# A change to a kernel

A Trainium2 kernel in raw Bass. Each change is traced through the code before it is run; then its result is given, and at the end why.

## The inputs

From the reference program:

~~~python
D_MODEL = 1024
BATCH = 1
SEQ = 512
DEPTH = 2
HEAD_DIM = 64
N_HEADS_A = D_MODEL // HEAD_DIM
WIDTH_A = N_HEADS_A * HEAD_DIM
N_Q_HEADS_B = D_MODEL // HEAD_DIM
N_KV_HEADS_B = 4
GROUP_B = N_Q_HEADS_B // N_KV_HEADS_B
WIDTH_B = N_Q_HEADS_B * HEAD_DIM
KV_WIDTH_B = N_KV_HEADS_B * HEAD_DIM
WINDOW = 128
Q_BLOCK = 128
ROT_DIM = HEAD_DIM // 4
ROPE_THETA = 500000.0
EPS = 1e-6
N_A_LAYERS = DEPTH // 2
N_B_LAYERS = DEPTH - N_A_LAYERS
DEPTH_2 = 1
D_MIX = D_MODEL
HG_HEADS = 4
HG_DK = 128
HG_DV = 128
HG_WIDTH = HG_HEADS * HG_DV
HG_CHUNK = 64
SA_HEADS = 4
SA_HEAD_DIM = 64
SA_WIDTH = SA_HEADS * SA_HEAD_DIM
IDX_HEADS = 8
IDX_DIM = 32
IDX_TOPK_MAX = 256
IDX_TOPK_DIV = 4
CV_WIDTH = D_MIX - HG_WIDTH - SA_WIDTH
CV_WIDTH_FILTER = 31
D_FF = 4 * D_MODEL
N_MOD = 6
NEG_BIG = -1e30
TINY = 1e-30
D_IN = sum(IN_SIZES)
_drawn_inputs = setup_inputs
def setup_inputs(seed=0):
    out = dict(first_inputs(seed))
    for name, value in second_inputs(seed + 1).items():
        if name != "x":
            out[name + "_2"] = value
    return out
def setup_inputs(seed=0):
    import zlib
    import numpy as np
    out = dict(_drawn_inputs(seed))
    spreads = {}
    factors = {'norm_a_g': 7.429,
     'b_forget': 4.405,
     'qnorm_a_g': 8.0,
     'knorm_a_g': 8.0,
     'kv_norm_g': 8.0,
     'knorm_b_g': 8.0,
     'norm_b_g': 8.0,
     'qnorm_b_g': 8.0,
     'sinks': 64.0,
     'norm_mix_w_2': 31.368,
     'hg_onorm_w_2': 64.0,
     'cv_b_2': 200.0,
     'cv_ln_w_2': 200.0,
     'cv_ln_b_2': 200.0,
     'ada_b_2': 7.212,
     'norm_mlp_w_2': 8.0,
     'cv_w_2': 12.502,
     'mlp_w1_2': 7.846,
     'mlp_w2_2': 7.245}
    for name, (base, spread) in spreads.items():
        noise = np.random.default_rng([zlib.crc32(name.encode()), seed]).standard_normal(out[name].shape)
        drawn = base * np.exp(spread * noise) if base else spread * noise
        out[name] = __import__('jax').numpy.asarray(drawn.astype(out[name].dtype))
    for name, factor in factors.items():
        out[name] = (out[name] * factor).astype(out[name].dtype)
    return out
~~~

## The kernel

This version passes the check below. Parts that the changes do not touch are left out, as marked.

~~~python
import math
import numpy as np
import concourse.bass as bass
from concourse import mybir
from contextlib import ExitStack
D = 1024
SEQ = 512
P = 128
KT = D // P
NQ = SEQ // P
DH = 64
WIDTH_A = 1024
# ... lines 13 to 16 left out
NEG = -1e30
HUGE = 3e38
# ... lines 19 to 22 left out
VEC = {}
# ... lines 24 to 65 left out
def wait(eng, sem, value):
    if not isinstance(value, int) or value > 0:
        eng.wait_ge(sem, value)
# ... lines 69 to 73 left out
AFTER.update({"h_gT": ("a_sq0", 8), "h_a0": ("a_sq1", 8), "h_early": ("a_wide", 10), "h_raw1": ("a_raw1", 8), "h_raw2": ("a_vraw", 8), "h_raw3": ("b_zraw", 8),
              "h_vturn": ("a_vturn", 8), "h_v": ("a_v", 8), "h_sum": ("b_rsum", 8), "h_products": ("b_scores", 32),
              "h_aT": ("b_exps", 64), "h_x": ("b_pT", 32), "h_exp": ("b_share", 8),
              "h_o": ("b_o", 16), "h_k": ("b_cos", 8), "h_state": ("b_negmax", 16), "h_meansq": ("b_spread", 8),
# ... lines 78 to 81 left out
for _n, _key in enumerate(("a", "kv", "mix", "mlp", "f")):
# ... lines 83 to 86 left out
                  for x, counter in (("log", "f_ln"), ("rooted", "f_raw"), ("spread", "c_ready"))})
    AFTER.update({f"half_{_key}": ("bk_done", 2 + 2 * _by) for _ in range(1) if _n > 1})
for _n, _key in enumerate(("a", "kv", "b", "mix", "mlp", "f")):
    _by = max(_n - 3, 0)
    AFTER.update({f"{x}_{_key}": (f"norm_{x}", 8 * (max(_n - 2 * (x == "h32"), 0) + _by)) for x in ("h32", "hhi", "lo")})
AFTER.update({"piece_hi": ("x_here1", 16 - 28), "piece_sum": ("x_here2", 16 - 12), "piece_third": ("x_here3", 16 - 4),
              "piece_lo_v": ("pos_here", 16 - 12), "piece_lo_g": ("later_here", 32 - 16), "pair_here0": ("ca_stored", 16),
              "pair_here1": ("ik_here", 64), "f_sum": ("const_here", 64 - 16), "f_sum_hi": ("kd_here", 128 - 12),
              "f_sum_lo": ("iw_there", 1 - 12), "x_part": ("angles", 1 - 28), "product_done": ("c_stored", 16 - 28)})
class Link:
    def __init__(self, eng, sem):
        self.eng, self.sem, self.base, self.here, self.i, self.per = eng, sem, 0, 0, 0, 0
    def __call__(self, *instructions):
        for ins in instructions:
            ins.then_inc(self.sem, 1)
            self.here += 1
        self.eng.wait_ge(self.sem, self.i * self.per + (self.base + self.here))
def repeated(eng, turns, body, link=None, first=0):
    start = link.here if link else 0
    body(first)
    if turns - first > 1:
        if link:
            per = link.here - start
# ... lines 110 to 123 left out
def build(nc, a, out):
    f32, f32r, bf16, i32, u16 = (mybir.dt.float32, mybir.dt.float32r, mybir.dt.bfloat16, mybir.dt.int32,
                                 mybir.dt.uint16)
    ALU, ACT, AX = mybir.AluOpType, mybir.ActivationFunctionType, mybir.AxisListType
    ctx = ExitStack()
    with ctx:
        def sb(name, shape, dt=f32):
            return ctx.enter_context(nc.sbuf_tensor(name, shape, dt))
        sems = {}
        def sem(name):
            counter, base = AFTER.get(name, (name, 0))
            if counter not in sems:
                sems[counter] = ctx.enter_context(nc.semaphore(counter))
            return sems[counter]
# ... lines 138 to 141 left out
        xT = sb("xT", [P, KT, SEQ])
        hi1, lo1 = sb("hi1", [P, KT, SEQ], f32r), sb("lo1", [P, KT, SEQ], f32r)
        hi2, lo2 = sb("hi2", [P, KT, SEQ], f32r), sb("lo2", [P, KT, SEQ], f32r)
# ... lines 145 to 152 stand in the diff
        turnm = sb("turnm", [P, P])
        epsc = sb("epsc", [P, 1])
        vecT = sb("vecT", [P, N_VEC])
        sq = sb("sq", [P, 2, SEQ])
        rms = sb("rms", [P, 2, SEQ])
        stat = sb("stat", [P, 2, 8, 4])
        modT = sb("modT", [P, 48])
        gainm = sb("gainm", [P, 16])
        modsum = sb("modsum", [P, 48])
        cth = sb("cth", [P, KT])
        cact = sb("cact", [P, KT])
        iwp = sb("iwp", [P, NQ, 8])
        best = sb("best", [P, 2, 8])
        sa = sb("sa", [P, 2, 4, 2, NQ])
        bs = sb("bs", [P, 2, 6, 2, NQ])
        bq = sb("bq", [P, 2, 4, 2, NQ])
        negsink = sb("negsink", [P, 16])
        dec = sb("dec", [P, 2, NQ])
        level = sb("level", [P, 7, 64], mybir.dt.uint8)
        early_ctx = ExitStack()
        def early(name, shape, dt=f32):
            return early_ctx.enter_context(nc.sbuf_tensor(name, shape, dt))
        adaw = early("adaw", [P, 2, KT, P])
        scr = early("scr", [P, 4096])
        cs = early("cs", [P, 2, SEQ])
        rinv = early("rinv", [P, 2, SEQ])
        tmp = early("tmp", [P, 2, SEQ])
        qraw, kraw, vraw = early("qraw", [P, SEQ]), early("kraw", [P, SEQ]), early("vraw", [P, SEQ])
        zraw, th = early("zraw", [P, SEQ]), early("th", [P, SEQ])
        qkv = early("qkv", [P, 3 * SEQ])
# ... lines 183 to 189 stand in the diff
        sumH = sb("sumH", [P, 3, 4, 2 * P], f32r)
        sb("beside_copies", [P, D])
        pieceH, pieceL = sb("pieceH", [P, PIECES, 4, P], f32r), sb("pieceL", [P, PIECES, 4, P], f32r)
# ... lines 193 to 199 stand in the diff
        tapT = vecT[:, VEC["taps"]:VEC["taps"] + 62]
        invf = vecT[:, VEC["inv_freq"]:VEC["inv_freq"] + 1]
        cosb, sinb = cs[:, 0, :], cs[:, 1, :]
        logits = scr[:, 0:1280]
        probs = scr[:, 1280:2560]
        probsT = scr[:, 2560:3840]
        qn, kn = qkv[:, 0:SEQ], qkv[:, SEQ:2 * SEQ]
        vp = qkv[:, 2 * SEQ:3 * SEQ].rearrange("p (q c) -> p q c", q=NQ)
        fz = kd[0:16, :, :]
        c_dram = nc.dram_tensor("c_dram", [16, SEQ], f32).ap()
        ca_dram = nc.dram_tensor("ca_dram", [1, D], f32).ap()
        allowed = qkv[:, 0:SEQ]
        iqT = cs
        ik4 = qraw
# ... lines 214 to 223 stand in the diff
        sel = flat[:, 0:1280]
        sqT, skT, svT = cbias, kd[:, 0:2, :], [vraw[:, :], zraw[:, :]]
        svp = vb[:, :, :, :].rearrange("p a b c -> p (a b c)").rearrange("p (q d) -> p q d", q=NQ)
        ca, cb, cth2 = [rms[:, 1, :], rinv[:, 1, :]], tmp, sq
        TAPS = 30
        cx = scr[:, 3072:4096].rearrange("p (c s) -> p c s", c=2)
# ... lines 230 to 232 left out
        zsig, hmean = [scr[:, at:at + SEQ] for at in (1920, 2432)]
        csq = cbias
        hq = qkv[:, SEQ:2 * SEQ]
        keT = scr[:, 1408:1792].rearrange("p (c k) -> p c k", c=3)
# ... lines 237 to 243 left out
        S = [ctx.enter_context(nc.psum_tensor(f"S{n}", [P, SEQ], f32)) for n in range(2)]
        T = [ctx.enter_context(nc.psum_tensor(f"T{n}", [P, SEQ], f32)) for n in range(2)]
# ... lines 246 to 258 left out
        piece_lo_v, piece_lo_g = sem("piece_lo_v"), sem("piece_lo_g")
# ... lines 260 to 296 left out
        A_ROUND = [[(3, 0, 4 * P)], [(2, 0, 3 * P)], [(1, 0, 2 * P), (0, 2 * P, P)]]
        A_BLOCKS = [[(3, 0), (3, 1), (3, 2), (3, 3)], [(2, 0), (2, 1), (2, 2)], [(1, 0), (1, 1), (0, 0)]]
        def unit_a(m, j):
            return Unit(UA + j if m == 0 else UA - 1 + 4 * m + j)
# ... lines 301 to 306 stand in the diff
        def unit_z(n):
            return Unit(UB + (2 * n + 2 if n < 7 else 15))
        def raised(t):
            return kd[:, 2 - 2 * (t % 2), :], kd[:, 3 - 2 * (t % 2), :]
# ... lines 311 to 314 left out
        def power(m):
            return S[0][:, :] if m == 1 else S[1][:, POWER_AT[m]:POWER_AT[m] + SEQ // m]
        def half_of(p):
            bank = T[1][:, p * 256:p * 256 + 256] if p < 2 else [S[0], T[1]][p % 2][:, 0:256]
# ... lines 319 to 326 left out
        def _(sp):
# ... lines 328 to 346 left out
            sp.dma_start(posi[:, :], a["positions"].rearrange("(a s) -> a s", a=1).partition_broadcast(P)
                         ).then_inc(sem("pos_here"), 16)
            repeated(sp, 6, pair_a, first=1)
            def load_cactb(dst):
                sp.dma_start(dst, ca_dram.partition_broadcast(P)).then_inc(sem("cactb_here"), 16)
            sp.wait_ge(sem("ca_stored"), 16)
# ... lines 353 to 383 left out
            at = 2
# ... lines 385 to 420 left out
            def pair_split(q):
                sp.wait_ge(*mark("piece_sum", 3 * q + 3))
                sp.wait_ge(*mark("piece_lo_g", 4 * q + 4))
            def load_pair(q):
                for n in range(2):
                    here = w_here[n] if q % 2 else sem(f"pair_here{n}")
                    sp.dma_start(pair_home(q)[:, n], a["weights"][UL + 34 + 2 * (q - 4) + n].rearrange("p (k n) -> p k n", k=KT)
                                 ).then_inc(here, 16)
# ... lines 429 to 481 left out
        def _(pool):
# ... lines 483 to 488 left out
                                ALU.subtract).then_inc(w_lo, 1)
            def split_next(u):
                if u.n + AHEAD < NU:
# ... lines 492 to 497 stand in the diff
            for n in range(4):
                split_next(Unit(UKV, n))
# ... lines 500 to 554 left out
            def low_of(q, i, home):
                pool.wait_ge(*mark("piece_hi", 7 * q + i + 1))
                g.tensor_tensor(pieceL[:, piece(q, i)], home, pieceH[:, piece(q, i)].bitcast(f32), ALU.subtract).then_inc(piece_lo_g, 1)
            def third_sum(q):
                raw = pair_home(q)
                pair_raw(pool, q)
                wait(pool, *mark("piece_lo_g", 4 * q - 1))
# ... lines 562 to 605 left out
        mm = nc.tensor.matmul
        FIRST, SECOND = range(KT // 2), range(KT // 2, KT)
        v, s = nc.vector, nc.scalar
        def rsqrt_scalar(link, which, scale, taken, done, mean=None):
            mean = rms[:, which, :] if mean is None else mean
            link(s.activation(rinv[:, which, :], N[:, :], ACT.Ln, bias=epsc[:, 0:1], scale=scale))
            s.activation(mean, N[:, :], ACT.Identity, bias=epsc[:, 0:1], scale=scale).then_inc(taken, 1)
            link(s.activation(rinv[:, which, :], rinv[:, which, :], ACT.Exp, scale=-0.5))
            s.activation(sq[:, which, :], rinv[:, which, :], ACT.Square).then_inc(done, 1)
        def rsqrt_vector(link, which, mean=None, root=None):
# ... lines 616 to 624 left out
        def square(act, key, k, x_ready, before=0):
# ... lines 626 to 628 left out
            s.activation((T if key == "mlp" else S)[k % 2][:, :] if k < KT - 1 else sq[:, 1, :], xT[:, k, :], ACT.Square).then_inc(sem(f"sq_{key}"), 1)
        n_log, n_mean, n_half, n_root = [stat[:, 0, 4 + n, :] for n in range(4)]
        def norm_scalar(act, key):
            act.wait_ge(sem(f"total_{key}"), 1 + since(f"total_{key}"))
            s.activation(n_log, N[:, 0:NQ], ACT.Ln, bias=epsc[:, 0:1], scale=1.0 / D).then_inc(sem(f"log_{key}"), 1)
            act.wait_ge(sem(f"log_{key}"), 1 + since(f"log_{key}"))
            s.activation(n_log, n_log, ACT.Exp, scale=-0.5).then_inc(sem(f"root_{key}"), 1)
# ... lines 636 to 639 left out
        def norm_high(act, key, tiles=range(KT)):
            _, _, shift, H, L = NORMS[key]
            for k in tiles:
                act.wait_ge(sem(f"h32_{key}"), k + 1 + since(f"h32_{key}"))
                bias = 0.0 if shift is None else modT[:, shift + k:shift + k + 1]
                s.activation(H[:, k, :], row_home(key, k), ACT.Identity, bias=bias).then_inc(sem(f"hhi_{key}"), 1)
# ... lines 646 to 651 left out
        def half_square(act, key, n, h, x_ready, before=0):
            act.wait_ge(x_ready, before + n + 1 + 2 * h)
            s.activation(sq[:, n - 6, HALF[h]], xT[:, n, HALF[h]], ACT.Square).then_inc(sem(f"sq_{key}"), 1)
        def half_scalar(act, key, h):
            part = n_log[:, 2 * h:2 * h + 2]
            act.wait_ge(sem(f"total_{key}"), 1 + h + since(f"total_{key}"))
            s.activation(part, N[:, 2 * h:2 * h + 2], ACT.Ln, bias=epsc[:, 0:1], scale=1.0 / D).then_inc(sem(f"log_{key}"), 1)
            act.wait_ge(sem(f"log_{key}"), 1 + h + since(f"log_{key}"))
            s.activation(part, part, ACT.Exp, scale=-0.5).then_inc(sem(f"root_{key}"), 1)
        def last_squares(act, key, x_ready, before=0):
# ... lines 662 to 665 left out
        def scaled_high(act, key, k):
            table, gain, _, H, _ = NORMS[key]
            s.activation(H[:, k, :], xT[:, k, :], ACT.Copy, scale=table[:, gain + k:gain + k + 1]).then_inc(sem(f"hhi_{key}"), 1)
# ... lines 669 to 711 left out
        def half_root(dve, link, key, h):
            half, root, x, mean = [t[:, 2 * h:2 * h + 2] for t in (n_half, n_root, n_log, n_mean)]
# ... lines 714 to 735 left out
        def half_vector(dve, link, ph, unit, gate, key, between=None):
# ... lines 737 to 767 left out
        def last_units(pe, ua, ub, H, L, frees, key):
            def half(n, h, part=range(KT)):
                u = [ua, ub][n]
                if part[0] == 0 and h == 0:
                    pe.wait_ge(w_lo, u.n + 1)
                    pe.wait_ge(*frees[n])
                home = (LATE[key][n] if h else G[u.bank])[:, HALF[h]]
                for k in part:
                    whi, wlo = wH[:, u.slot, k, :], wL[:, u.slot, k, :]
                    mm(home, whi, H[:, k, HALF[h]], start=(k == 0), stop=False)
                    mm(home, whi, L[:, k, HALF[h]], start=False, stop=False)
                    last = mm(home, wlo, H[:, k, HALF[h]], start=False, stop=(k == KT - 1))
                if part[-1] == KT - 1:
                    last.then_inc(gemm_done if h else sem(f"half_{key}"), 1)
# ... lines 782 to 872 left out
        def silu_scalar_1(act, link, ph, n, z, th):
            link(s.activation(th, z, ACT.Abs))
            link(s.activation(th, th, ACT.Exp, scale=-1.0))
            s.activation(th, th, ACT.Ln, bias=1.0).then_inc(sem(f"{ph}_softplus"), 1)
# ... lines 877 to 880 left out
        def silu_scalar_2(act, ph, n, th):
            act.wait_ge(sem(f"{ph}_logsig"), n + 1 + since(f"{ph}_logsig"))
            s.activation(th, th, ACT.Exp).then_inc(sem(f"{ph}_sigmoid"), 1)
# ... lines 884 to 924 left out
        def gated_high(act, ph, t, H):
            act.wait_ge(sem(f"{ph}_gated"), t + 1 + since(f"{ph}_gated"))
            s.activation(H[:, bass.ds(t, 1), :], og[:, :].unsqueeze(1), ACT.Copy).then_inc(sem(f"{ph}_gated_hi"), 1)
# ... lines 928 to 955 left out
        def ada_block(dve, b, fresh=None, copy=cactb):
# ... lines 957 to 961 left out
            v.tensor_tensor_reduce(out=home, in0=home, in1=copy, scale=1.0, scalar=0.0,
                                   op0=ALU.mult, op1=ALU.add, accum_out=modsum[:, b.n:b.n + 1]).then_inc(sem("ada_summed"), 1)
        def scores_a(pe, n, r):
            pe.wait_ge(sem("a_qk"), 2 * n + 2)
            wait(pe, sem("a_logits"), 8 * n + 2 * r)
# ... lines 967 to 988 stand in the diff
            slot = ring[:, turn % 2 * 1024:turn % 2 * 1024 + 1024]
            done = 8 * n + 2 * r
            for h in range(2):
                for q, at, w in A_ROUND[r]:
                    done += 1
                    act.wait_ge(sem("a_logits"), done)
                    part = slot[:, h * 512 + at:h * 512 + at + w]
                    s.activation(part, part, ACT.Exp, bias=sa[:, n % 2, LOW, h, q:q + 1], scale=-1.0,
                                 accum_out=sa[:, n % 2, ASUM, h, q:q + 1]).then_inc(sem("a_exps"), 1)
        def turn_a(pe, n, r):
            turn = 3 * n + r
            slot = ring[:, turn % 2 * 1024:turn % 2 * 1024 + 1024]
            for h in range(2):
                pe.wait_ge(sem("a_exps"), 8 * n + 2 * r + (h + 1) * len(A_ROUND[r]))
                wait(pe, sem("a_pT_out"), 2 * turn + h - 1)
# ... lines 1004 to 1009 left out
        def take_turned_a(act, n, r):
            turn = 3 * n + r
            slot = ringT[:, turn % 2 * 1024:turn % 2 * 1024 + 1024]
            w = len(A_BLOCKS[r]) * P
            for h in range(2):
                act.wait_ge(sem("a_pT"), 2 * turn + h + 1)
                wait(act, sem("a_o"), turn - 1)
                s.activation(slot[:, h * 512:h * 512 + w], T[h][:, 0:w], ACT.Copy).then_inc(sem("a_pT_out"), 1)
        def mix_a(pe, n, r):
            turn = 3 * n + r
# ... lines 1020 to 1022 left out
            pe.wait_ge(sem("a_pT_out"), 2 * turn + 2)
# ... lines 1024 to 1028 left out
        def shares_a(dve, n):
            dve.wait_ge(sem("a_exps"), 8 * n + 8)
            v.reciprocal(sa[:, n % 2, ASHARE], sa[:, n % 2, ASUM]).then_inc(sem("a_share"), 1)
# ... lines 1032 to 1054 left out
        def scores_c(pe, k):
# ... lines 1056 to 1058 left out
            for i, (q, at, w) in enumerate(A_ROUND[r]):
                for h in range(2):
                    if i == 0 and k:
                        pe.wait_ge(sem("a_logits"), 64 + C_DONE[k - 1] + (h + 1) * (C_DONE[k] - C_DONE[k - 1]) // 2)
                    lo, hi = h * DH, (h + 1) * DH
                    last = mm(S[h][:, at:at + w], sqT[lo:hi, t, q * P:(q + 1) * P], skT[lo:hi, t, 0:w], start=(i == 0),
                              stop=(i == len(A_ROUND[r]) - 1))
                    if i == len(A_ROUND[r]) - 1:
                        last.then_inc(sem("a_scores"), 1)
        def logits_c(dve, k):
            t, r = C_TURNS[k]
            for h in range(2):
                dve.wait_ge(sem("a_scores"), 48 + 2 * k + h + 1)
                dve.wait_ge(sem("a_pT"), 45 + 2 * k + h)
                for q, at, w in A_ROUND[r]:
                    v.memset(sa[:, t, AFREE, h, q:q + 1], 0.0)
                    v.tensor_tensor_reduce(out=slot_c(k)[:, h * 512 + at:h * 512 + at + w], in0=S[h][:, at:at + w],
                                           in1=sel[:, A_AT[q]:A_AT[q] + w], scale=-1.0, scalar=HUGE, op0=ALU.add, op1=ALU.min,
                                           accum_out=sa[:, t, LOW, h, q:q + 1]).then_inc(sem("a_logits"), 1)
        def exps_c(act, k):
            t, r = C_TURNS[k]
            done = 64 + C_DONE[k]
            for h in range(2):
                for q, at, w in A_ROUND[r]:
# ... lines 1083 to 1085 left out
                    s.activation(part, part, ACT.Exp, bias=sa[:, t, LOW, h, q:q + 1], scale=-1.0,
                                 accum_out=sa[:, t, ASUM, h, q:q + 1]).then_inc(sem("a_exps"), 1)
        def turn_c(pe, k):
            t, r = C_TURNS[k]
            for h in range(2):
                pe.wait_ge(sem("a_exps"), 64 + C_DONE[k] + (h + 1) * len(A_ROUND[r]))
# ... lines 1092 to 1114 left out
        def shares_c(dve, t):
            dve.wait_ge(sem("a_exps"), 64 + C_DONE[5 + t])
            v.reciprocal(sa[:, t, ASHARE], sa[:, t, ASUM]).then_inc(sem("a_share"), 1)
# ... lines 1118 to 1142 left out
        def scale_a(dve, m, j):
# ... lines 1144 to 1147 left out
            v.tensor_tensor(dst[:, :], (S[0] if (m, j) == (0, 1) else G[u.bank])[:, :], root_a, ALU.mult).then_inc(sem(done), 1)
        def take_az(act, link, n):
            act.wait_ge(sem("a_zraw"), n + 1)
# ... lines 1151 to 1194 stand in the diff
                    s.activation(st[:, SINKE, h, :], st[:, NEGM, h, :], ACT.Exp, bias=sinkb[:, 2 * n + h:2 * n + h + 1]
                                 ).then_inc(sem("b_sinke"), 1)
        def shares_b(dve, link, n):
            st = bs[:, n % 2]
            dve.wait_ge(sem("b_sinke"), 2 * n + 2)
            link(v.tensor_tensor(st[:, TOTAL, :, :], st[:, SUM, :, :], st[:, SINKE, :, :], ALU.add))
            v.reciprocal(st[:, SHARE, :, :], st[:, TOTAL, :, :]).then_inc(sem("b_share"), 1)
        B_BLOCKS = [[(0, 0), (1, 0), (1, 1)], [(2, 1), (2, 2), (3, 2), (3, 3)]]
        def turn_b(pe, n, r, h):
# ... lines 1204 to 1210 stand in the diff
            for h in range(2):
                act.wait_ge(sem("b_pT"), 4 * n + 2 * r + h + 1)
                wait(act, sem("b_o"), 2 * n + r)
                s.activation(pbT[:, h * 512:h * 512 + w], T[h][:, 0:w], ACT.Copy).then_inc(sem("b_pT_out"), 1)
        def mix_b(pe, n, r):
# ... lines 1216 to 1218 left out
            for i, (q, kt) in enumerate(B_BLOCKS[r]):
                for h in range(2):
                    last = mm(O[h * DH:(h + 1) * DH, q * P:(q + 1) * P], vb[:, n // 2, kt, :],
                              pbT[:, h * 512 + i * P:h * 512 + (i + 1) * P], start=(q != kt or q == 0), stop=(q == kt))
# ... lines 1223 to 1260 left out
        def take_q(act, m):
# ... lines 1262 to 1266 left out
            s.activation(q_high, G[u.bank][:, :], ACT.Copy, scale=gains[:, 2:3]).then_inc(sem("b_raw"), 1)
        def root_scalar_q(act, link, m):
            st = bq[:, m % 2]
            if m == 0:
                act.wait_ge(sem("b_rsum"), 1)
            else:
                act.wait_ge(sem("b_pT"), 4 * (m - 1) + 2)
# ... lines 1274 to 1276 left out
            s.activation(st[:, SQUARE], st[:, ROOT], ACT.Square).then_inc(sem("b_root"), 1)
        def root_vector_q(dve, link, m):
            st = bq[:, m % 2]
# ... lines 1280 to 1294 left out
        def sin_q(dve, m):
# ... lines 1296 to 1300 left out
            wait(dve, sem("b_scores"), 4 * m)
            v.tensor_tensor(qn[:, :], tmp2[:, 0, :], tmp2[:, 1, :], ALU.add).then_inc(sem("b_q"), 1)
# ... lines 1303 to 1320 left out
        def _(pe):
# ... lines 1322 to 1367 left out
            pe.wait_ge(sem("const_here"), 16 * 4)
            norm_spread(pe, "a")
            gemm_a(0, 1, range(3, KT))
            sum_tensor(pe, "a", 0, 0, mark("meansq_a", 1))
            gemm_a(0, 2, FIRST)
            sum_tensor(pe, "a", 0, 1, mark("a_sum0_taken", 1))
            gemm_a(0, 2, SECOND)
            gemm_a(1, 0, range(2))
            turn_v(0)
            pe.wait_ge(sem("later_here"), 32)
            for n in range(8):
                more = n < 7
                if more:
                    gemm_a(n + 1, 0, FIRST if n else range(2, 4))
                scores_a(pe, n, 0)
                if more:
# ... lines 1384 to 1434 left out
            def spread_bk(n):
                pe.wait_ge(sem("bk_root"), 1)
                wait(pe, sem("bk_done"), n)
                for q in range(NQ):
                    for h in range(2):
                        at = 8 * n + 4 * h + q
# ... lines 1441 to 1534 left out
            def index_scores(first, last_):
                for n in range(first, last_):
                    q, lo = 1 + n // 8, 32 * (n % 4)
# ... lines 1538 to 1540 left out
                    mm(index_bank(n)[:, 0:(q + 1) * P], iqT[lo:lo + 32, n % 8 // 4, q * P:(q + 1) * P],
                       ik4[lo:lo + 32, 0:(q + 1) * P], start=True, stop=True, tile_position=(lo, 0)).then_inc(sem("i_scores"), 1)
# ... lines 1543 to 1575 left out
            def product(t, p):
# ... lines 1577 to 1587 left out
                for c in range(NQ):
# ... lines 1589 to 1591 left out
                    for b in range(2):
                        at = slice(c * P + 64 * b, c * P + 64 * b + 64)
# ... lines 1594 to 1664 left out
            def fill(t, k, part=range(KT // 2)):
                half = [4 * (k % 2) + n for n in part]
# ... lines 1667 to 1792 left out
            def product(q, i, home, moving, first, tiles=range(4)):
                at = piece(q, i)
# ... lines 1795 to 1805 left out
            def product_1(q):
                c, p = divmod(q, 4)
                pe.wait_ge(*mark("piece_lo_g", 4 * q + 1))
# ... lines 1809 to 1814 left out
            def product_5(q):
                c, p = divmod(q, 4)
                pe.wait_ge(*mark("piece_lo_v", 3 * q + 1))
# ... lines 1818 to 1821 left out
            def product_6(q, tiles=range(4)):
                c, p = divmod(q, 4)
                pe.wait_ge(*mark("piece_lo_v", 3 * q + 2))
# ... lines 1825 to 1827 left out
            def product_3(q, tiles=range(4)):
                c, p = divmod(q, 4)
                pe.wait_ge(*mark("piece_lo_v", 3 * q + 3))
# ... lines 1831 to 1833 left out
            def product_2(q):
                c, p = divmod(q, 4)
                pe.wait_ge(*mark("piece_lo_g", 4 * q + 2))
# ... lines 1837 to 1839 left out
            def product_7(q):
                c, p = divmod(q, 4)
                pe.wait_ge(*mark("piece_lo_g", 4 * q + 3))
# ... lines 1843 to 1845 left out
            def product_4(q):
                c, p = divmod(q, 4)
                pe.wait_ge(*mark("piece_lo_g", 4 * q + 4))
# ... lines 1849 to 1927 left out
            for q in (2, 3):
                last = nc.tensor.transpose(S[0][:, q * P:(q + 1) * P], n_root[:, q:q + 1].broadcast_to((P, P)), ident[:, :])
            last.then_inc(sem("end_spread"), 1)
        @block.scalar
        def _(act):
# ... lines 1933 to 1938 left out
            def split_next(u):
                if u.n + AHEAD < NU:
                    split_hi(Unit(u.n + AHEAD))
# ... lines 1942 to 1949 stand in the diff
                square(act, "a", k, sem(f"x_here{k // 2}"), x_here - k - 1)
            for k in range(KT):
                act.wait_ge(sem(f"x_here{k // 2}"), 16 if k > 1 else 32)
# ... lines 1953 to 1978 left out
            link(s.activation(fz[:, 1, :], fz[:, 0, :], ACT.Abs, bias=bfg[:, 0:1]))
            square_a(0, 0)
            link(s.activation(fz[:, 2, :], fz[:, 1, :], ACT.Exp, scale=-1.0))
            s.activation(fz[:, 3, :], fz[:, 2, :], ACT.Ln, bias=1.0).then_inc(sem("forget_ln"), 1)
# ... lines 1983 to 1986 left out
            act.dma_start(c_dram, fz[:, 3, :]).then_inc(sem("c_stored"), 16)
            silu_scalar_2(act, "c", 0, cth[:, :])
            root_scalar(act, link, "a", 0, 1)
            def load_c(n):
# ... lines 1991 to 1998 stand in the diff
            act.wait_ge(sem("c_silu"), 1)
            act.dma_start(ca_dram.rearrange("o (p k) -> p (o k)", p=P), cact[:, :]).then_inc(sem("ca_stored"), 16)
            for n in range(8):
# ... lines 2002 to 2050 left out
            def gained_bk(n):
                s.activation(tmp[:, n, :], [qraw, kraw][n][:, :], ACT.Copy, scale=gains[:, 3:4]).then_inc(sem("bk_gained"), 1)
# ... lines 2053 to 2060 left out
            s.activation(k_exp, N[:, 0:16], ACT.Ln, bias=epsc[:, 0:1], scale=1.0 / DH).then_inc(sem("bk_log"), 1)
            act.wait_ge(*mark("bk_log", 1))
            s.activation(k_exp, k_exp, ACT.Exp, scale=-0.5).then_inc(sem("bk_exp"), 1)
# ... lines 2064 to 2115 left out
            def raw(n):
# ... lines 2117 to 2123 left out
                s.activation(places[n][0], (N if n == 2 else G[u.bank])[:, :], ACT.Copy, scale=places[n][1]).then_inc(sem("i_raw"), 1)
# ... lines 2125 to 2132 left out
            def terms(first, last_):
                if first == 0:
                    act.wait_ge(sem("conv_in"), 2)
                    for k in range(2):
                        s.activation(cacc[:, k, :], cx[:, k, :], ACT.Identity, scale=tapT[:, 2 * TAPS + k:2 * TAPS + k + 1],
                                     bias=vecT[:, VEC["cv_b_2"] + k:VEC["cv_b_2"] + k + 1]).then_inc(sem("conv_term"), 1)
# ... lines 2139 to 2143 left out
            def relu_i(first, last_):
                for n in range(first, last_):
                    act.wait_ge(sem("i_scores"), n + 1)
                    bank = I_BANKS[n % 6][:, 0:(n // 8 + 2) * P]
                    s.activation(bank, bank, ACT.Relu, scale=IDX_SCALE).then_inc(sem("i_relu"), 1)
# ... lines 2149 to 2203 left out
            def factor(t):
# ... lines 2205 to 2209 left out
                s.activation(power(1), gl, ACT.Exp).then_inc(sem("h_exp"), 1)
# ... lines 2211 to 2221 left out
            def keys(t):
# ... lines 2223 to 2225 left out
                s.activation(raised(t)[1], klog, ACT.Exp, scale=-1.0).then_inc(sem("h_k"), 1)
# ... lines 2227 to 2368 left out
            def square_f(k, ready):
                if k == 1:
                    act.wait_ge(*mark("piece_lo_g", 4 * PAIRS - 1))
# ... lines 2372 to 2443 left out
            s.activation(end_root, S[0][:, HALF[1]], ACT.Copy).then_inc(sem("end_root"), 1)
        @block.vector
        def _(dve):
# ... lines 2447 to 2496 left out
            def angles(part):
                if part == 0:
                    dve.wait_ge(sem("pos_here"), 16)
# ... lines 2500 to 2505 left out
            def normed_a(m, which, src, dst):
                normed_vector(dve, link, "a", m, which, src, dst, which, mark("a_scores", 6 * m), sem("a_qk"))
# ... lines 2508 to 2514 left out
            dve.wait_ge(sem("const_here"), 16 * 4)
# ... lines 2516 to 2658 left out
            dve.wait_ge(sem("ada_summed"), ADA_OM)
            link(v.tensor_tensor(modT[:, 0:24], modsum[:, 0:24], vecT[:, 0:24], ALU.add))
            link(v.scalar_tensor_tensor(out=gainm[:, 0:8], in0=modT[:, 8:16], scalar=1.0,
# ... lines 2662 to 2668 stand in the diff
                            ALU.mult).then_inc(sem("iw_there"), 1)
            dve.wait_ge(sem("iw_there"), 1)
            v.tensor_copy(sel[:, 0:P], causal)
# ... lines 2672 to 2757 left out
            def joined(t, p):
# ... lines 2759 to 2765 left out
                v.copy_predicated(aT[:, :, :], mask.unsqueeze(1).broadcast_to((P, NQ, 64)), half_of(p)).then_inc(sem("h_aT"), 1)
# ... lines 2767 to 2915 left out
            def low_of(q, i):
                dve.wait_ge(*mark("piece_hi", 7 * q + i + 1))
                v.tensor_tensor(pieceL[:, piece(q, i)], second_bank if i == S2 else first_bank, pieceH[:, piece(q, i)].bitcast(f32),
                                ALU.subtract).then_inc(piece_lo_v, 1)
            def sum_1(q):
                raw = pair_home(q)
                pair_raw(dve, q)
                wait(dve, *mark("piece_lo_v", 3 * q))
# ... lines 2924 to 2927 left out
            def sum_4(q):
                dve.wait_ge(*mark("piece_lo_v", 3 * q + 1))
# ... lines 2930 to 3103 left out
def packed(inputs):
    f32 = np.float32
    half = lambda t: (np.ascontiguousarray(t, f32).view(np.uint32) >> 16).astype(np.uint16)
    rows = lambda t: np.asarray(t, f32).reshape(-1, P).T
    held = {"x": rows(inputs["x"][0].T.reshape(KT, P, SEQ).transpose(0, 2, 1)).reshape(P, KT, SEQ),
# ... lines 3109 to 3112 left out
    held["weights"] = weights
    held["ada"] = np.asarray(inputs["ada_w_2"][0]).T.reshape(48, P, KT, P).transpose(0, 1, 3, 2).reshape(48, P, D)
    vectors = np.zeros((P, N_VEC), f32)
# ... lines 3116 to 3119 left out
    for n, name in enumerate(["qnorm_a_g", "knorm_a_g", "qnorm_b_g", "knorm_b_g"]):
        vectors[:, VEC["gains"] + n] = np.tile(np.asarray(inputs[name]).reshape(DH), 2)
    vectors[:, VEC["sinks"]:VEC["sinks"] + 16] = np.asarray(inputs["sinks"]).reshape(1, 16)
    vectors[0:16, VEC["b_forget"]] = np.asarray(inputs["b_forget"]).reshape(16)
    for p in range(P):
        if p % DH < 16:
# ... lines 3126 to 3132 stand in the diff
        pair[h:h + DH, h:h + DH] = 1.0
        for r in range(8):
            turn[h + 8 + r, h + r] = -1.0
# ... lines 3136 to 3145 stand in the diff
    held["level"] = np.tile(np.stack(levels, 1), (2, 1, 1)).astype(np.uint8)
    return held
def kernel(**inputs):
    import numpy as np
# ... lines 3150 to 3153 left out
    for name, value in packed(inputs).items():
        value = np.ascontiguousarray(value)
# ... lines 3156 to 3161 left out
~~~

## The check

Each version is built for the chip and then run in the instruction-level simulator with its race detector on. The run must end, and the outputs must be finite and agree with the reference within bounds. A version can fail by a data race, a semaphore race, a deadlock, NaN or inf, wrong values, a read of memory that it has not written, or a refusal by the build. The simulator fills memory that was never written with NaN and refuses most reads of bytes that still belong to an earlier tile.

## Change 1, to the kernel above

~~~diff
--- before.py
+++ after.py
@@ -145,8 +145,7 @@
         w32 = sb("w32", [P, 2, KT, P])
         wH, wL = sb("wH", [P, SLOTS, KT, P], f32r), sb("wL", [P, SLOTS, KT, P], f32r)
         ident = sb("ident", [P, P])
-        identb = sb("identb", [P, P], bf16)
-        band = sb("band", [P, 3, P], bf16)
+        band = sb("band", [P, 2, P])
         ones = sb("ones", [P, P])
         pair1 = sb("pair1", [P, P])
         pair_r = sb("pair_r", [P, P], f32r)
@@ -183,7 +182,7 @@
         sg = early("sg", [P, SEQ])
         og = early("og", [P, SEQ])
         cbias = early("cbias", [P, 2, SEQ])
-        kd = early("kd", [P, 4, SEQ])
+        kd = early("kd", [P, 10, SEQ])
         vb = early("vb", [P, 4, NQ, DH])
         early_ctx.close()
         last_h, last_l = sb("last_h", [P, 4, 2 * P], f32r), sb("last_l", [P, 4, 2 * P], f32r)
@@ -193,7 +192,7 @@
         sumL = sb("sumL", [P, 3, 4, 2 * P], f32r)
         wp = sb("wp", [P, 2, KT, P])
         relu, later_half = sb("relu", [P, SEQ]), sb("later_half", [P, 2 * P])
-        causal = band[:, 0, :]
+        causal, band_row = band[:, 1, :], band[:, :, :].rearrange("p a k -> p (a k)")
         gains = vecT[:, VEC["gains"]:VEC["gains"] + 4]
         bfg = vecT[0:16, VEC["b_forget"]:VEC["b_forget"] + 1]
         sinkb = vecT[:, VEC["sinks"]:VEC["sinks"] + 16]
@@ -214,10 +213,10 @@
         flat = adaw[:, :, :, :].rearrange("p a k n -> p (a k n)")
         adab = flat.rearrange("p (b k) -> p b k", b=2)
         cactb, cactb_a = scr[:, 3072:4096], cbias[:, :, :].rearrange("p a s -> p (a s)")
-        pb, pbT = scr[:, 1024:2048], scr[:, 2048:3072]
+        pbs, pbT = [scr[:, 1024:2048], kd[:, 5:7, :].rearrange("p a s -> p (a s)")], scr[:, 2048:3072]
         ring, ringT = scr[:, 0:2048], scr[:, 2048:4096]
         LOW, ASUM, ASHARE, AFREE = range(4)
-        TOP, NEGM, SUM, SINKE, TOTAL, SHARE = range(6)
+        LEAST, NEGM, SUM, SINKE, TOTAL, SHARE = range(6)
         MEAN, SQUARE, ROOT, MINUS = range(4)
         bk = bq[:, :, :, :, :].rearrange("p a b h q -> p (a b h q)")
         k_exp, k_mean, k_half, k_root = [bk[:, 16 * n:16 * n + 16] for n in range(4)]
@@ -301,6 +300,19 @@
         def unit_az(n):
             return Unit(UA + (4 * n + 6 if n < 7 else 31))
         AT_AT = [0, 512, 896, 1152]
+        BIAS_AT = [896, 1024, 512, 0]
+        def bias_a(n):
+            return kd[:, 5 * (n % 2):5 * (n % 2) + 5, :].rearrange("p a s -> p (a s)").rearrange("p (h c) -> p h c", h=2)
+        def mask_bias(pool, n):
+            g, bias = nc.gpsimd, bias_a(n)
+            masked = causal.unsqueeze(1).broadcast_to((P, 2, P))
+            pool.wait_ge(sem(f"c_here{n % 2}"), 16 * (n // 2 + 1))
+            g.tensor_tensor(bias[:, :, 384:512], bias[:, :, 384:512], masked, ALU.add).then_inc(sem("a_bias"), 1)
+            pool.wait_ge(sem(f"c_again{n % 2}"), 16 * (n // 2 + 1))
+            g.tensor_tensor(bias[:, :, 768:896], bias[:, :, 768:896], masked, ALU.add).then_inc(sem("a_bias"), 1)
+            g.tensor_copy(bias[:, :, 1024:1152], bias[:, :, 0:128])
+            g.tensor_tensor(bias[:, :, 1152:1280], bias[:, :, 128:256], masked, ALU.add)
+            g.tensor_tensor(bias[:, :, 896:1024], bias[:, :, 0:128], masked, ALU.add).then_inc(sem("a_bias"), 1)
         B_ROUND = [[(0, 0, P), (1, P, 2 * P)], [(2, 0, 2 * P), (3, 2 * P, 2 * P)]]
         def unit_q(m):
             return Unit(UB + max(2 * m - 1, 0))
@@ -492,6 +504,9 @@
                     split_lo(Unit(u.n + AHEAD))
             pool.wait_ge(w_lo, AHEAD)
             split_next(Unit(0))
+            pool.wait_ge(sem("const_here"), 16 * 4)
+            for n in range(8):
+                mask_bias(pool, n)
             pool.wait_ge(w_lo, UA + AHEAD + 32)
             for n in range(8):
                 split_next(Unit(UOA, n))
@@ -967,22 +982,21 @@
             for i, (q, at, w) in enumerate(A_ROUND[r]):
                 for h in range(2):
                     lo, hi = h * DH, (h + 1) * DH
-                    mm(S[h][:, at:at + w], qn[lo:hi, q * P:(q + 1) * P], kn[lo:hi, 0:w], start=(i == 0), stop=False)
-            for h in range(2):
-                for i, (q, at, w) in enumerate(A_ROUND[r]):
-                    last = mm(S[h][:, at + w - P:at + w], identb[:, :], causal, start=False, stop=(i == len(A_ROUND[r]) - 1))
-                last.then_inc(sem("a_scores"), 1)
+                    last = mm(S[h][:, at:at + w], qn[lo:hi, q * P:(q + 1) * P], kn[lo:hi, 0:w], start=(i == 0),
+                              stop=(i == len(A_ROUND[r]) - 1))
+                    if i == len(A_ROUND[r]) - 1:
+                        last.then_inc(sem("a_scores"), 1)
         def logits_a(dve, n, r):
             turn = 3 * n + r
             slot = ring[:, turn % 2 * 1024:turn % 2 * 1024 + 1024]
-            dve.wait_ge(sem(f"c_here{n % 2}"), 16 * (n // 2 + 1))
+            dve.wait_ge(sem("a_bias"), 3 * n + r + 1)
             for h in range(2):
                 dve.wait_ge(sem("a_scores"), 2 * turn + h + 1)
                 wait(dve, sem("a_pT"), 2 * turn - 3 + h)
                 for q, at, w in A_ROUND[r]:
                     v.memset(sa[:, n % 2, AFREE, h, q:q + 1], 0.0)
                     v.tensor_tensor_reduce(out=slot[:, h * 512 + at:h * 512 + at + w], in0=S[h][:, at:at + w],
-                                           in1=kd[:, n % 2 * 2 + h, 0:w], scale=-1.0, scalar=HUGE, op0=ALU.add, op1=ALU.min,
+                                           in1=bias_a(n)[:, h, BIAS_AT[q]:BIAS_AT[q] + w], scale=-1.0, scalar=HUGE, op0=ALU.add, op1=ALU.min,
                                            accum_out=sa[:, n % 2, LOW, h, q:q + 1]).then_inc(sem("a_logits"), 1)
         def exps_a(act, n, r):
             turn = 3 * n + r
@@ -1151,44 +1165,37 @@
             silu_scalar_1(act, link, "a", n, zraw[:, :], th[:, :])
         def scores_b(pe, n, r):
             pe.wait_ge(sem("b_q"), n + 1)
-            wait(pe, sem("b_exps"), 8 * n + 4 * r)
-            for h in range(2):
-                if r == 0:
-                    mm(S[h][:, 0:3 * P], identb[:, :], band[:, :, :].rearrange("p a k -> p (a k)"), start=True, stop=False)
-                else:
-                    mm(S[h][:, :].rearrange("p (q k) -> p q k", q=2), identb[:, :],
-                       band[:, 1:3, :].rearrange("p a k -> p (a k)").unsqueeze(1).broadcast_to((P, 2, 2 * P)),
-                       start=True, stop=False)
+            wait(pe, sem("b_negmax"), 2 * n + r)
             for q, at, w in B_ROUND[r]:
                 for h in range(2):
                     lo, hi, k0 = h * DH, (h + 1) * DH, max(q - 1, 0) * P
                     last = mm(S[h][:, at:at + w], qn[lo:hi, q * P:(q + 1) * P], kd[lo:hi, n // 2, k0:k0 + w],
-                              start=False, stop=q % 2 == 1)
+                              start=q % 2 == 0, stop=q % 2 == 1)
                     if q % 2:
                         last.then_inc(sem("b_scores"), 1)
         def maxima_b(dve, link, n, r):
-            st = bs[:, n % 2]
+            st, turn = bs[:, n % 2], 2 * n + r
             for h in range(2):
-                dve.wait_ge(sem("b_scores"), 4 * n + 2 * r + h + 1)
-                if r == 0:
-                    v.reduce_max(st[:, TOP, h, 0:1], S[h][:, 0:P], AX.X)
-                    last = v.reduce_max(st[:, TOP, h, 1:2], S[h][:, P:3 * P], AX.X)
-                else:
-                    last = v.reduce_max(st[:, TOP, h, 2:4], S[h][:, :].rearrange("p (q k) -> p q k", q=2), AX.X)
+                dve.wait_ge(sem("b_scores"), 2 * turn + h + 1)
+                wait(dve, sem("b_pT"), 2 * turn - 3 + h)
+                for q, at, w in B_ROUND[r]:
+                    v.memset(sa[:, n % 2, AFREE, h, q:q + 1], 0.0)
+                    last = v.tensor_tensor_reduce(out=pbs[r][:, h * 512 + at:h * 512 + at + w], in0=S[h][:, at:at + w],
+                                                  in1=band_row[:, 2 * P - w:2 * P], scale=-1.0, scalar=HUGE, op0=ALU.add,
+                                                  op1=ALU.min, accum_out=st[:, LEAST, h, q:q + 1])
             qs = slice(2 * r, 2 * r + 2)
             link(last)
-            link(v.tensor_tensor(st[:, TOP, :, qs], st[:, TOP, :, qs], bq[:, n % 2, MINUS, :, qs], ALU.mult))
-            v.tensor_tensor(st[:, NEGM, :, qs], st[:, TOP, :, qs],
+            link(v.tensor_tensor(st[:, LEAST, :, qs], st[:, LEAST, :, qs], bq[:, n % 2, ROOT, :, qs], ALU.mult))
+            v.tensor_tensor(st[:, NEGM, :, qs], st[:, LEAST, :, qs],
                             negsink[:, 2 * n:2 * n + 2].unsqueeze(2).broadcast_to((P, 2, 2)), ALU.min
                             ).then_inc(sem("b_negmax"), 1)
         def exps_b(act, n, r):
             st = bs[:, n % 2]
             act.wait_ge(sem("b_negmax"), 2 * n + r + 1)
             for h in range(2):
-                wait(act, sem("b_pT"), 4 * n + 2 * r + h - 1)
                 for q, at, w in B_ROUND[r]:
-                    s.activation(pb[:, h * 512 + at:h * 512 + at + w], S[h][:, at:at + w], ACT.Exp,
-                                 bias=st[:, NEGM, h, q:q + 1], scale=bq[:, n % 2, ROOT, h, q:q + 1],
+                    part = pbs[r][:, h * 512 + at:h * 512 + at + w]
+                    s.activation(part, part, ACT.Exp, bias=st[:, NEGM, h, q:q + 1], scale=bq[:, n % 2, MINUS, h, q:q + 1],
                                  accum_out=st[:, SUM, h, q:q + 1]).then_inc(sem("b_exps"), 1)
             if r == 1:
                 for h in range(2):
@@ -1204,7 +1211,7 @@
             pe.wait_ge(sem("b_exps"), 8 * n + 4 * r + 2 * h + 2)
             wait(pe, sem("b_pT_out"), 4 * n + 2 * r + h - 1)
             for i in range(len(B_BLOCKS[r])):
-                last = nc.tensor.transpose(T[h][:, i * P:(i + 1) * P], pb[:, h * 512 + i * P:h * 512 + (i + 1) * P], ident[:, :])
+                last = nc.tensor.transpose(T[h][:, i * P:(i + 1) * P], pbs[r][:, h * 512 + i * P:h * 512 + (i + 1) * P], ident[:, :])
             last.then_inc(sem("b_pT"), 1)
         def take_turned_b(act, n, r):
             w = len(B_BLOCKS[r]) * P
@@ -1942,8 +1949,7 @@
             act.dma_start(vecT[:, :], a["vectors"]).then_inc(sem("x_here0"), 16)
             for dst, name in ((ident, "ident"), (pair1, "pair1"), (turnm, "turnm")):
                 act.dma_start(dst[:, :], a[name]).then_inc(sem("const_here"), 16)
-            act.dma_start(band[:, :, :].bitcast(u16), a["band"]).then_inc(sem("const_here"), 16)
-            act.dma_start(identb[:, :].bitcast(u16), a["identb"]).then_inc(sem("later_here"), 16)
+            act.dma_start(band[:, :, :], a["band"]).then_inc(sem("const_here"), 16)
             act.dma_start(level[:, :, :], a["level"]).then_inc(sem("later_here"), 16)
             def square_x(k):
                 x_here = 16 if k > 1 else 32
@@ -1991,8 +1997,9 @@
                 wait(act, sem("a_logits"), (n - 1) * 8)
                 if n == 0:
                     act.wait_ge(sem("c_stored"), 16)
-                act.dma_start(kd[:, n % 2 * 2:n % 2 * 2 + 2, :], c_dram[2 * n:2 * n + 2, :].partition_broadcast(P)
-                              ).then_inc(sem(f"c_here{n % 2}"), 16)
+                for at, here in ((0, "c_here"), (SEQ, "c_again")):
+                    act.dma_start(bias_a(n)[:, :, at:at + SEQ], c_dram[2 * n:2 * n + 2, :].partition_broadcast(P)
+                                  ).then_inc(sem(f"{here}{n % 2}"), 16)
             load_c(0)
             split_a(2)
             load_c(1)
@@ -2662,7 +2669,7 @@
                                         in1=vecT[:, VEC["norm_mix_w_2"]:VEC["norm_mix_w_2"] + 8], op0=ALU.add, op1=ALU.mult))
             v.memset(stat[:, 0, 0, 0:1], 0.0).then_inc(sem("mod"), 1)
             half_vector(dve, link, "b", lambda n: Unit(UOB, n), None, "mix")
-            dve.wait_ge(sem("later_here"), 32)
+            dve.wait_ge(sem("later_here"), 16)
             link(v.memset(allowed[:, 0:3 * P], 0.0), v.tensor_copy(allowed[:, 3 * P:SEQ], causal))
             dve.wait_ge(sem("iw_turned"), 1)
             v.tensor_scalar(iwp[:, :, :], T[0][:, :].rearrange("p (q c) -> p q c", q=NQ)[:, :, 32:40], 8 ** -0.5, None,
@@ -3126,7 +3133,6 @@
             vectors[p, VEC["inv_freq"]] = ROPE[p % 8]
     held["vectors"] = vectors
     held["ident"] = np.eye(P, dtype=f32)
-    held["identb"] = half(np.eye(P))
     pair = np.zeros((P, P), f32)
     turn = np.zeros((P, P), f32)
     for h in (0, DH):
@@ -3136,10 +3142,10 @@
             turn[h + r, h + 8 + r] = 1.0
     held["pair1"], held["turnm"] = pair, turn
     at = np.arange(P)
-    band = np.zeros((P, 3, P), f32)
-    band[:, 0, :] = band[:, 2, :] = np.where(at[None, :] <= at[:, None], 0.0, NEG)
-    band[:, 1, :] = np.where(at[None, :] > at[:, None], 0.0, NEG)
-    held["band"] = half(band)
+    band = np.zeros((P, 2, P), f32)
+    band[:, 0, :] = np.where(at[None, :] > at[:, None], 0.0, NEG)
+    band[:, 1, :] = np.where(at[None, :] <= at[:, None], 0.0, NEG)
+    held["band"] = band
     at = np.arange(64)
     apart = np.where(at[None, :] > at[:, None], at[None, :] ^ at[:, None], 0)
     levels = [(apart >= 32 >> n) & (apart < 64 >> n) for n in range(6)] + [at[None, :] == at[:, None]]
~~~

### Trace

1. Hunks in order.
 - 145: `identb` removed; `band` becomes `[P, 2, P]` fp32.
 - 183: `kd` goes from 4 to 10 rows of 512.
 - 193: `causal` becomes `band[:, 1, :]`; `band_row` is new.
 - 214: `pb` becomes the list `pbs`, whose second entry is `kd` rows 5 and 6; `TOP` becomes `LEAST`.
 - 301: new `BIAS_AT`, `bias_a`, `mask_bias` on GPSIMD, with new counter `a_bias` and waits on `c_here`, `c_again`.
 - 492: the pool queue runs `mask_bias` for eight head pairs.
 - 967: `scores_a` loses its mask matmuls; `logits_a` waits on `a_bias` and reads `bias_a`.
 - 1151 and 1204: B scores without mask matmuls; the mask is added in a VectorE reduce into `pbs[r]`; exponentials run in place; transposes read `pbs[r]`.
 - 1942: `band` load in fp32; the `identb` load, with its 16 on `later_here`, is gone.
 - 1991: two loads per head pair, `c_here` and `c_again`.
 - 2662: the DVE wait on `later_here` goes from 32 to 16.
 - 3126 and 3136: host arrays to match.

2. Space. `identb` was 256 bytes and `band` 768 bytes per partition; the new `band` is 2 * 128 * 4 = 1024. That part balances. `kd` grows by 6 * 2048 = 12288 bytes in the early region. `SLOTS` and other sizes are left out, so no total can be formed. The growth also moves `vb`, which is declared after `kd`, relative to the later tensors that reuse the region. The deciding uses of those later tensors are far down the kernel.

3. Constants. `const_here` still gets `ident`, `pair1`, `turnm`, `band`: 4 * 16 = 64. The waits `sem("const_here"), 16 * 4` and the base `"f_sum": ("const_here", 64 - 16)` agree with that. The fp32 `band` tile is loaded from the fp32 array `held["band"]`, both `[P, 2, P]`. This closes.

4. Bias layout. `bias_a(n)` is five rows seen as two halves of 1280 columns. The loads put c at 0:512 and again at 512:1024. Query block 3 (r=0) reads 0:512, with the mask added at 384:512. Block 2 (r=1) reads 512:896, mask at 768:896. Block 1 reads 1024:1280, from the copy of 0:128 and the masked 128:256. Block 0 reads 896:1024, rewritten as c[0:128] plus mask. Every width matches `A_ROUND`: 512, 384, 256, 128. All columns have a writer.

5. Are those writes ordered? The pool waits for `c_here` and `c_again` at 16 * (n // 2 + 1), with one counter per parity. The next load of the same parity follows `wait(act, sem("a_logits"), (n - 1) * 8)` in `load_c`; its value for n=2 is 8, which is head pair 0 done. `a_bias` rises three times per head pair and DVE waits for 3n + r + 1. The third increment is on the last of three pool instructions; each Q7 core works on its own 16 partitions, and the Trainium skill's GPSIMD page says an instruction completes when all eight cores are done, with each core taking up its share in sequence. No partition is crossed and there is no PSUM operand. This closes.

6. Does head 0's DMA overwrite `fz`? `fz` is `kd[0:16, :, :]`, with rows 0 to 3 in use. The store to `c_dram` reads `fz[:, 3, :]` and raises `c_stored` by 16; `if n == 0: act.wait_ge(sem("c_stored"), 16)` stands before the first load. Closed.

7. Pool queue order. `split_next(Unit(0))` is followed by `const_here` at 64 and eight `mask_bias` calls, then `w_lo` at `UA + AHEAD + 32`. Before the change the pool also went straight into that `w_lo` wait, so the A-layer low splits up to that count must come from another engine. The new block therefore does not withhold those increments.

8. Now `later_here`, which lost an increment. Loads that raise it: formerly `identb` (16) and `level` (16), a total of 32. Now only `act.dma_start(level[:, :, :], a["level"])` raises it, giving 16. Waits: the DVE one is lowered to 16. On PE the printed line before the head loop is `pe.wait_ge(sem("later_here"), 32)`, directly after `turn_v(0)`. Is it altered? The hunk at 1204 has line shift +7 after it (1204 to 1211), and the next hunk also starts at shift +7 (1942 to 1949). No hunk lies between, so the PE line, at about 1377, keeps 32.

9. Can something else supply the missing 16? `AFTER` gives `"piece_lo_g": ("later_here", 32 - 16)`. Pieces begin at q = 4, as `UL + 34 + 2 * (q - 4) + n` shows, so the first index 4 * 4 = 16 offsets the -16, and the formula says the loads leave exactly 32. That rules out a further hidden load on this counter in the passing version. The only other increments are the `piece_lo_g` ones from `low_of` on pool, which wait on `mark("piece_hi", ...)` for the last stage of the program. They come after the pool has passed all eight `mask_bias` calls and everything following.

10. Follow the stall. PE reaches the wait with the counter at 16 and never issues `scores_a(pe, 0, 0)`. `a_scores` therefore stays at 0. DVE stops in `logits_a` at `dve.wait_ge(sem("a_scores"), 2 * turn + h + 1)`, value 1, so `a_logits` stays 0. ScalarE stops at `act.wait_ge(sem("a_logits"), done)`. `load_c(2)` needs `a_logits` at 8, so `c_here0` stays at 16 and pool stops in `mask_bias(2)`, which needs 32. Pool thus cannot reach `low_of`, and `piece_lo_g` cannot rise. The cycle is closed and independent of timing.

11. The remaining places, briefly. In `maxima_b`, `band_row[:, 2 * P - w:2 * P]` gives only the causal half for w=128 and both halves for 256, matching the blocks. The sign flip is consistent: least of the negated scores times `ROOT`, then exponent scale `MINUS`. `pbs[1]` occupies `kd` rows 5 and 6 after the A heads. `piece_lo_g` marks would also be off by 16 later, but that stage is not reached.

12. Forecast. The removed `identb` load took 16 from `later_here`, while the PE wait for 32 stays. Step 10 shows all four engines stopped at the first attention head, on every schedule. Possible overlay trouble from the moved `vb` belongs to later code and would not be met first; a refusal for space cannot be computed from what is printed and is the main alternative. A deadlock is expected.

Verdict before the run: it deadlocks (chance of passing: 3 in 100).

### Result

The version deadlocked.

~~~text
DeadlockException: Deadlock detected!
simulate(): machine quiescent with 66 timeline(s) still parked — deadlock:
  core 0 I-11749: parked on SemWait { wait: SyncWait { sync_type: semaphore, id: 159, ant_name: Some("a_scores"), wait_mode: sem_ge_imm, wait_value: Some(1), wait_reg: None }, receive_overhead_ns: 7 }
  core 0 I-1510: parked on SemWait { wait: SyncWait { sync_type: semaphore, id: 109, ant_name: Some("later_here"), wait_mode: sem_ge_imm, wait_value: Some(32), wait_reg: None }, receive_overhead_ns: 29 }
  core 0 I-15161: parked on SemWait { wait: SyncWait { sync_type: semaphore, id: 103, ant_name: Some("w_lo"), wait_mode: sem_ge_reg, wait_value: None, wait_reg: Some("SP_tmp_81") }, receive_overhead_ns: 0 }
[cut]
~~~

## Trying a fix

Step 8 found this: I-1510 is the PE wait for `later_here` at 32, while the `level` load alone gives 16; I-11749 is the `a_scores` wait at 1 of step 10. The message is cut. Both the PE count and the base in `"piece_lo_g": ("later_here", 32 - 16)` must drop by the removed 16.

~~~diff
--- before.py
+++ after.py
@@ -91,5 +91,5 @@
     AFTER.update({f"{x}_{_key}": (f"norm_{x}", 8 * (max(_n - 2 * (x == "h32"), 0) + _by)) for x in ("h32", "hhi", "lo")})
 AFTER.update({"piece_hi": ("x_here1", 16 - 28), "piece_sum": ("x_here2", 16 - 12), "piece_third": ("x_here3", 16 - 4),
-              "piece_lo_v": ("pos_here", 16 - 12), "piece_lo_g": ("later_here", 32 - 16), "pair_here0": ("ca_stored", 16),
+              "piece_lo_v": ("pos_here", 16 - 12), "piece_lo_g": ("later_here", 16 - 16), "pair_here0": ("ca_stored", 16),
               "pair_here1": ("ik_here", 64), "f_sum": ("const_here", 64 - 16), "f_sum_hi": ("kd_here", 128 - 12),
               "f_sum_lo": ("iw_there", 1 - 12), "x_part": ("angles", 1 - 28), "product_done": ("c_stored", 16 - 28)})
@@ -1382,5 +1382,5 @@
             gemm_a(1, 0, range(2))
             turn_v(0)
-            pe.wait_ge(sem("later_here"), 32)
+            pe.wait_ge(sem("later_here"), 16)
             for n in range(8):
                 more = n < 7
~~~

The `level` load now satisfies the PE wait, and the first low piece, index 17, is expected at count 17, which is 16 from the load plus one increment. No storage is added. The remaining risk is a fault that the deadlock hid: `kd` is longer, so `vb` lies elsewhere beneath the later tensors, and the new `pbs[1]` shares `kd` rows 5 and 6. Neither printed order shows a conflict, so a pass is more likely than not. Chance of passing: 70 in 100.

The patched version passed the check.

The run confirms both counts together: PE passes its wait at 16, and the later marks no longer expect 16 more. Neither edit was run alone, and the patched version was not run on a chip. The fault is cured and the whole change is kept. PE still waits for the `level` load, although no printed PE line reads `level`, so that wait is probably more order than needed.

## Why change 1 failed

The deciding rule comes from the code: a wait passes only when its counter has reached its value. Before the change the `identb` and `level` loads together supplied the 32 that PE's wait and the base of `piece_lo_g` both assumed. PE used `identb` from those two loads in `scores_a` and `scores_b`, and it no longer does. A chip would hang too, since the only increments left for that counter lie behind the stall.

The trace in hindsight. Steps 8 to 10 decided it. Step 10's counts hold: (n - 1) * 8 for n = 2 is 8, and `mask_bias(2)` needs 16 * 2 = 32; the lines that call `load_c(2)` are left out. Step 12 puts all four engines at the first attention head, but by step 10 pool stops later, in `mask_bias(2)`. The space and `vb` doubts of steps 2 and 12 rested on left-out lines; the patched version, which keeps those buffers, settles both for the check. Step 11's `piece_lo_g` marks, 16 too high, were by the code a second fault behind the first; the patched version has the base at `16 - 16`, and no run showed that fault alone.

To carry over. When a change adds or removes an increment of a shared semaphore, recount every wait on that counter on every engine, and every base offset in the table that reuses the counter for a later stage.
